# A change to a kernel

A Trainium2 kernel in raw Bass. Each change is traced through the code before it is run; then its result is given, and at the end why.

## The inputs

From the reference program:

~~~python
D_MODEL = 2048
BATCH = 1
SEQ = 256
DEPTH = 2
MIX_WIDTH = D_MODEL
A_HEAD_DIM = 64
A_WIDTH = 3 * D_MODEL // 8
A_Q_HEADS = A_WIDTH // A_HEAD_DIM
A_KV_HEADS = A_Q_HEADS // 3
A_GROUP = A_Q_HEADS // A_KV_HEADS
A_KV_WIDTH = A_KV_HEADS * A_HEAD_DIM
WINDOW = 128
ATTN_BLOCK = 128
ROPE_THETA = 500000.0
ROT_DIM = A_HEAD_DIM // 4
B_WIDTH = D_MODEL // 4
B_CONV_WIDTH = 31
C_HEAD_DIM = 128
C_HEADS = (MIX_WIDTH - A_WIDTH - B_WIDTH) // C_HEAD_DIM
C_WIDTH = C_HEADS * C_HEAD_DIM
C_CONV_WIDTH = 4
CHUNK = 64
EPS = 1e-6
MAX_POS_OFFSET = 4096
COL_SPLITS = (A_WIDTH, A_KV_WIDTH, A_KV_WIDTH, A_WIDTH,
              2 * B_WIDTH, B_WIDTH,
              3 * C_WIDTH, C_HEADS, C_HEADS, C_WIDTH)
IN_COLS = sum(COL_SPLITS)
EXPAND = 2
D_INNER = EXPAND * D_MODEL
PLE_DIM = 256
N_MIXERS = 2
POOL_WINDOWS = (2, 4, 8, 16)
N_POOL_GROUPS = len(POOL_WINDOWS)
POOL_GROUP_DIM = D_INNER // N_POOL_GROUPS
LRU_HEADS = 16
LRU_BLOCK = D_INNER // LRU_HEADS
CONV_WIDTH = 4
def setup_inputs(seed=0):
    out = dict(first_inputs(seed))
    for name, value in second_inputs(seed + 1).items():
        if name != "x":
            out[name + "_2"] = value
    return out
def setup_inputs(seed=0):
    import zlib
    import numpy as np
    out = dict(_drawn_inputs(seed))
    spreads = {}
    factors = {'norm_w': 2.894,
     'q_norm_w': 8.0,
     'k_norm_w': 8.0,
     'sinks': 18.051,
     'b_conv_b': 5.075,
     'b_ln_w': 8.0,
     'b_ln_b': 8.0,
     'b_pw_b': 6.482,
     'c_onorm_w': 5.056,
     'conv_b_2': 26.952,
     'lru_ba_2': 194.001,
     'lru_bx_2': 64.0,
     'g_ple_in_2': 32.84,
     'g_pre_2': 6.934,
     'g_post_2': 8.0,
     'pool_b_2': 8.0,
     'pool_scale_2': 8.0,
     'lru_wa_2': 4.732,
     'g_ple_out_2': 8.0}
    for name, (base, spread) in spreads.items():
        noise = np.random.default_rng([zlib.crc32(name.encode()), seed]).standard_normal(out[name].shape)
        drawn = base * np.exp(spread * noise) if base else spread * noise
        out[name] = __import__('jax').numpy.asarray(drawn.astype(out[name].dtype))
    for name, factor in factors.items():
        out[name] = (out[name] * factor).astype(out[name].dtype)
    return out
~~~

## The kernel

This version passes the check below. Parts that the changes do not touch are left out, as marked.

~~~python
import numpy as np
import concourse.bass as bass
from concourse import mybir
from contextlib import ExitStack
F32 = mybir.dt.float32
F32R = mybir.dt.float32r
I32 = mybir.dt.int32
ALU = mybir.AluOpType
ACT = mybir.ActivationFunctionType
AX = mybir.AxisListType
# ... lines 11 to 17 stand in the diff
        "chunk", "half", "norm_p", "dn_p", "cf_p", "at_p",
        "hi", "ev_a", "norm_a", "dn_a", "cf_a", "at_a", "y_a", "u_a", "step_a", "post_a",
        "lo", "ev_v", "norm_v", "dn_v", "cf_v", "at_v", "y_v", "x_v", "uc_v", "d_v", "z_v", "step_v", "post_v")
def plan():
    ch = []
    def cols(name, l, c0, n, nkt=16, step=4):
        for k in range(0, nkt, step):
            ch.append((name, l, k, min(step, nkt - k), c0, n))
    for l in range(2):
        for c in (2048, 2560):
            cols("w_in", l, c, 512, step=2 if l == 0 and c == 2048 else 4)
        cols("w_vba", l, 0, 268)
        for c in (3584, 4096, 4608, 5120):
            cols("w_in", l, c, 512)
        cols("w_in", l, 5632, 256, step=8)
        cols("w_in", l, 5900, 512)
        cols("w_in", l, 6412, 256, step=8)
        for c in (3072, 0, 512):
            cols("w_in", l, c, 512)
        cols("w_in", l, 1280, 512)
        cols("b_pw_w", l, 0, 512, nkt=4)
        cols("w_in", l, 1792, 256, step=8)
# ... lines 40 to 42 left out
        for part, gs in ((early, (0, 1)), (soon, (0, 1)), (early + soon, (2,)), (soon + late, (3,))):
            for g in gs:
                for k, n in part:
                    ch.append(("w_out", l, k, n, 512 * g, 512))
    def u(l, g, i):
        cols("w_in_2", l, 1024 * g + 512 * i, 512)
    def z(l, g, i):
        cols("w_in_2", l, 4096 + 1024 * g + 512 * i, 512)
    def o(l, g):
        for i in range(4):
            for k in (0, 4):
                ch.append(("w_out_2", l, 8 * g + k, 4, 512 * i, 512))
    def pool(g):
        for i in range(2):
            for k in (0, 4):
                ch.append(("pool_w_2", g, k, 4, 512 * i, 512))
    def gates(n):
        ch.append(("lru_w", 0, 8 * n, 8, 0, 256))
    def post(l):
        for g in range(2):
            ch.append(("w_ple_2", l, 0, 2, 1024 * g, 1024))
        for g in range(4):
            cols("w_ple_gate_2", l, 512 * g, 512)
    u(0, 0, 0), u(0, 0, 1)
    for g in range(4):
        z(0, g, 0), z(0, g, 1)
        if g > 0:
            o(0, g - 1)
# ... lines 71 to 77 stand in the diff
        if n < 7:
            z(1, n // 2, n % 2)
            u(1, (n + 1) // 2, (n + 1) % 2)
        if n in (2, 4):
            o(1, n // 2 - 1)
        gates(n)
# ... lines 84 to 86 left out
    for k in (0, 4):
        for i in range(4):
            ch.append(("w_out_2", 1, 24 + k, 4, 512 * i, 512))
    post(1)
    return ch
def const_columns():
# ... lines 93 to 111 left out
    for g, w in enumerate((2, 4, 8, 16)):
# ... lines 113 to 115 left out
CHAN = ["norm_w", "b_conv_w", "b_conv_b", "b_ln_w", "b_ln_b", "b_pw_b", "c_conv_w", "c_onorm_w", "g_pre_2",
        "pool_b_2", "pool_scale_2", "conv_w_2", "conv_b_2", "lru_ba_2", "lru_bx_2", "lru_L_2", "g_ple_in_2"]
ROW = ["q_norm_w", "k_norm_w", "sinks", "c_a_log", "c_dt_bias"]
SHAPE = {"norm_w": (2, 2048), "b_conv_w": (2, 31, 512), "b_conv_b": (2, 512), "b_ln_w": (2, 512), "b_ln_b": (2, 512),
# ... lines 120 to 123 left out
def table_order():
    first = ["eps", "norm_w", "ones", "ident", "invf", "b_conv_w", "b_conv_b", "c_conv_w", "c_a_log", "c_dt_bias"]
# ... lines 126 to 133 left out
class Signals:
    def __init__(self, nc, ctx):
        self.sem = {n: ctx.enter_context(nc.semaphore("s_" + n)) for n in SEMS}
        self.count = {}
        self.at = {}
        self.bank = {}
# ... lines 140 to 146 left out
    def to(self, name, *key):
        return self.sem[name], self.at[name, key] if self.final else 1
# ... lines 149 to 159 left out
    def wait_ge(self, sem, value):
        if self.seen.get(id(sem), 0) < value:
            self.seen[id(sem)] = value
            self.e.wait_ge(sem, value)
def rest(n):
    for _ in range(n):
        yield
# ... lines 167 to 181 left out
def program(nc, wall, tab, pos_d, pT_d, xin, xT_d, gpost_d, gplo_d, xsave, out):
    chunks = plan()
    NCH = len(chunks)
    AT, NT = column_table()
    split_at = [c for c in range(NCH) if chunks[c][0] in SPLIT]
    split_no = {c: s for s, c in enumerate(split_at)}
# ... lines 188 to 193 stand in the diff
        W = ctx.enter_context(nc.sbuf_tensor("W", [128, NRAW, SLOT], F32))
        WL = nc.alloc_sbuf_tensor_at("WL", [128, NRAW, SLOT], F32R, offset=nc.sbuf_base - 4 * NRAW * SLOT)
# ... lines 196 to 203 stand in the diff
            return nc.alloc_sbuf_tensor_at(name, shape, dt, offset=q_at + 4 * off)
        X = over("X", 10240, [128, 2, 2048])
        Y = over("Y", 0, [128, 16, 256])
        X0 = over("X0", 0, [128, 16, 256])
        SQ0 = over("SQ0", 4096, [128, 16, 256])
        O = over("O", 0, [128, 2, 2048])
# ... lines 210 to 215 left out
        PS = ctx.enter_context(nc.psum_tensor("PS", [128, 4096], F32))
        K = Signals(nc, ctx)
        up, to = K.up, K.to
        def tb(name, off=0, n=1):
            return TB[:, AT[name] + off:AT[name] + off + n]
        def tbl(name, n=128):
            return TB[:, AT[name]:AT[name] + n]
        def row(name, l):
            w = SHAPE[name][1]
            return TB[:, AT[name] + l * w:AT[name] + (l + 1) * w]
        def sc(off, n):
            assert off + n <= NQ - 4096, (off, n)
            return Q[:, 4096 + off:4096 + off + n]
        def quad(ap):
            return ap.rearrange("p (u c) -> p u c", u=4)
        def pair(ap):
# ... lines 232 to 238 stand in the diff
                return PS[:, 2048 * (g % 2) + 512 * b:2048 * (g % 2) + 512 * b + 512]
            if g in LAST_G:
                return PS[:, 1024 * (g % 4) + 512 * b:1024 * (g % 4) + 512 * b + 512]
            return PS[:, 1024 * (g % 2) + 512 * b:1024 * (g % 2) + 512 * b + 512]
        def sums(g, b, k):
            v = PS[:, 2048 * (g % 2) + 1024 * b:2048 * (g % 2) + 1024 * b + 1024]
            return v.rearrange("p (i k t) -> p i k t", i=2, k=2)[:, :, k, :]
        def sbank(*key):
            i = K.bank.get(key, 0)
            return PS[:, 2048 + 512 * i:2560 + 512 * i]
        ident, ones = tbl("ident"), tbl("ones")
        NH, NM = AT["ones"] + 128, AT["c_dt_bias"] + 12
# ... lines 251 to 261 left out
        UU, TT_, XX = sc(0, 1536), sc(1536, 1536), sc(3072, 1536)
        TC, UC, XC = TT_[:, 0:768], TT_[:, 768:1536], XX[:, 0:768]
# ... lines 264 to 275 left out
        PTH = nc.alloc_sbuf_tensor_at("PTH", [128, 2, 256], F32R, offset=q_at - 4 * 512)
        ZT = Q[:, 8192:10240].rearrange("p (i c) -> p i c", i=8)
        PU, PA, PB = (Q[:, 18432 + 1088 * k:19520 + 1088 * k].rearrange("p (i c) -> p i c", i=4) for k in range(3))
        RAWL = Q[:, 14336:15372].rearrange("p (i c) -> p i c", i=4)
        UCS = (Q[:, 15372:16396], Q[:, 20512:21536])
# ... lines 281 to 286 stand in the diff
        ng = SM[:, 672:704]
        LEVELS = (4, 8, 16, 32, 64, 128)
        def rb(n):
            return RBT[:, :].unsqueeze(1).to_broadcast([128, n, 256])
        def hl_of(n, kt):
# ... lines 292 to 299 left out
        for c, ch in enumerate(chunks):
            count[ch[0], ch[1]] = c
        za_end = {}
        for c, (name, l, k0, nk, c0, n) in enumerate(chunks):
            if name == "w_in" and c0 == 1792:
                za_end[l] = c
        out_end = [count["w_out", l] for l in range(2)]
        lru_end = max(c for c, ch in enumerate(chunks) if ch[0] == "w_in_2" and ch[1] == 1)
        pool_end = max(c for c, ch in enumerate(chunks) if ch[0] == "w_in_2" and ch[1] == 0)
        gate_end = [count["w_ple_gate_2", l] for l in range(2)]
        ple_end = count["w_ple_2", 0]
        SOON = (0, 4, 6, 10, 14)
        free_h = {}
        for c, (name, l, k0, nk, c0, n) in enumerate(chunks):
            if name == "w_out" and c0 == 1536:
                free_h[l + 1, k0] = c
        H_END = {1: out_end[0], 2: out_end[1], 3: pool_end, 4: gate_end[0], 5: lru_end}
        def sync(e, w):
# ... lines 318 to 320 left out
            for c, (name, l, k0, nk, c0, n) in enumerate(chunks):
# ... lines 322 to 326 left out
                if c >= NRAW:
                    w.wait_ge(*to("chunk", c - NRAW))
                m = nk * n
                e.dma_start(W[:, c % NRAW, 0:m], wall[off:off + 128 * m].rearrange("(p f) -> p f", p=128)).then_inc(
                    *up(f"w{c % NRAW}", c, by=16))
# ... lines 332 to 341 left out
        def tensor(e, w):
# ... lines 343 to 345 left out
            def mm(o, l, r, start=True, stop=True):
                return e.matmul(o, l, r, start=start, stop=stop, skip_group_check=True)
            def side(key, *free):
# ... lines 349 to 353 left out
                K.bank[key] = i
                return PS[:, 2048 + 512 * i:2560 + 512 * i]
            def released(g):
                before = (g - 3, g - 2) if g in (POOL_G[1], LRU_G[1]) else (g - 2,)
                if g in range(LAST_G.start, LAST_G.stop + 2):
                    before = ((LRU_G[-2], LRU_G[-2], LRU_G[-1], LRU_G[-1]) + tuple(LAST_G))[g - LAST_G.start:][:1]
# ... lines 360 to 363 left out
                if g in (POOL_G[0], LRU_G[0]):
# ... lines 365 to 367 left out
            class Group:
                def __init__(self, src, ready, ncols, mode, nk):
# ... lines 370 to 372 left out
                    self.bank = [bank(self.g, b) for b in range(4 if mode == "wide" else 2)]
                def feed(self, kts=None, col=0, half=None):
                    c = here["c"]
                    name, l, k0, nk, c0, n = chunks[c]
                    if c in split_no:
                        s = split_no[c] % NSPL
                        hi, lo = (v[:, i, 0:nk * n].rearrange("p (k n) -> p k n", k=nk)
                                  for v, i in ((WH, s), (WL, c % NRAW)))
                        w.wait_ge(*to("lo", c))
                    else:
                        raw = W[:, c % NRAW, 0:nk * n].rearrange("p (k n) -> p k n", k=nk)
                        w.wait_ge(*to(f"w{c % NRAW}", c))
                    if self.done == 0:
                        released(self.g)
                    kts = range(k0, k0 + nk) if kts is None else kts
                    for kl, kt in enumerate(kts):
# ... lines 389 to 391 left out
                        x = x if isinstance(x, tuple) else (x[:, 0], x[:, 1], x) if c in split_no else x
                        if c not in split_no:
                            passes = ((raw, x),)
                        elif self.mode == "wide":
                            passes = ((lo, x[0]), (hi, x[2].rearrange("p k t -> p (k t)")))
                        else:
                            passes = ((lo, x[0]), (hi, x[1]), (hi, x[0]))
                        for n_p, (wt, s) in enumerate(passes):
                            first = self.done == 0 and n_p == 0
                            last = self.done == self.nk - 1 and n_p == len(passes) - 1
# ... lines 402 to 415 left out
                            if end and half is None:
                                i.then_inc(*up("chunk", c))
# ... lines 418 to 424 left out
                def halves(self, l):
                    c = here["c"]
                    name, _, k0, nk, c0, n = chunks[c]
                    hi, lo = (v[:, i, 0:nk * n].rearrange("p (k n) -> p k n", k=nk)
                              for v, i in ((WH, split_no[c] % NSPL), (WL, c % NRAW)))
                    w.wait_ge(*to("lo", c))
                    for j in range(2):
# ... lines 432 to 436 left out
                        i.then_inc(*(up("chunk", c) if j else up("half", "t0", l)))
# ... lines 438 to 480 left out
            def opening(n, *steps, mode="cm"):
                def factors():
# ... lines 483 to 485 left out
                    mm(b[:, 0:256], ones, SM[:, 704:960]).then_inc(*up("norm_p", n, "rb"))
# ... lines 487 to 494 left out
            def decays(l):
# ... lines 496 to 499 left out
                mm(b[:, 16:28], ones, gs[:, 12:24], start=False).then_inc(*up("dn_p", l, "gc"))
# ... lines 501 to 507 left out
            def delta_net(l):
# ... lines 509 to 511 left out
                for k in range(6):
                    b = side(("dn", l, "ss", k), ("dn_a", l, "ln", k))
                    mm(b, ones, sq[:, 512 * k:512 * k + 512]).then_inc(*up("dn_p", l, "ss", k))
# ... lines 515 to 533 left out
                lo, hi = slice(0, 64), slice(64, 128)
# ... lines 535 to 682 left out
                for k in range(3):
                    b = side(("dn", l, "on", k), ("dn_a", l, "on", k))
                    mm(b, ones, DI[:, 512 * k:512 * k + 512]).then_inc(*up("dn_p", l, "on", k))
# ... lines 686 to 699 left out
            def attention(l):
# ... lines 701 to 748 left out
                for n in range(3):
                    b = side(("at", l, "av", n), ("at_v", l, "av", n))
                    for j in range(2):
                        for q in range(2):
                            h = 4 * n + 2 * j + q
                            o = b[64 * q:64 * q + 64, 256 * j:256 * j + 256]
                            vs = slice(64 * (h // 3), 64 * (h // 3) + 64)
                            mm(o[:, 0:128], av[:, 0, vs], s3[:, h, 0:128], start=(j == 0))
                            mm(o[:, 128:256], av[:, 0, vs], s3[:, h, 128:256], start=False, stop=False)
                            i = mm(o[:, 128:256], av[:, 1, vs], s3[:, h, 256:384], start=False)
# ... lines 759 to 809 left out
            def out_part(l, g, halves=1):
                if l == 0:
                    def ready(kt):
                        return [("y_v", "pool", g, (kt - 8 * g) // 4)]
                else:
                    def ready(kt):
                        n = 2 * g + (kt - 8 * g) // 4
                        return [("y_v", "lru", n, (kt % 4) // 2 if n == 7 else 0)]
                for hf in range(halves):
                    for i in range(4):
                        Group(lambda kt: YS[:, kt - 8 * g], ready, 512, "tm",
                              8 // halves).all()
            def pool_layer():
                assert here["g"] + 1 == POOL_G[0]
# ... lines 824 to 830 left out
                for g in range(4):
                    proj(2, 512, "wide")
                    proj(2, 512, "wide")
                    if g > 0:
                        out_part(0, g - 1)
                    for i in range(2):
                        Group(lambda kt: D[:, kt], lambda kt: [("d_v", g, kt // 4)], 512, "wide",
# ... lines 838 to 861 stand in the diff
                            i.then_inc(*up("chunk", c))
                    here["c"] += 1
                    for _ in range(4):
                        pump()
                assert here["g"] + 1 == LRU_G[0]
# ... lines 867 to 869 left out
                for n in range(8):
# ... lines 871 to 873 left out
                    if n in (2, 4):
                        out_part(1, n // 2 - 1)
                    gates(n)
                    if n == 6:
                        out_part(1, 2)
                proj(4, 512, "wide")
                out_part(1, 3, halves=2)
            def post(l, n):
# ... lines 882 to 892 left out
                g.halves(l)
# ... lines 894 to 900 left out
        def scalar(e, w):
# ... lines 902 to 904 left out
            def act(o, a, f, *sig, lag=0, **k):
                if len(past) > lag:
                    w.wait_ge(*past[-1 - lag])
                sig = sig or ("step_a",)
                e.activation(o, a, f, **k).then_inc(*up(*sig))
                past.append((K.sem[sig[0]], K.count[sig[0]]))
            def lnexp():
                e.preload_act_table_set(LNEXP)
            def high(c):
                if c >= NCH or c not in split_no:
                    return
                s, m = split_no[c], chunks[c][3] * chunks[c][5]
                w.wait_ge(*to(f"w{c % NRAW}", c))
                if s >= NSPL:
                    w.wait_ge(*to("chunk", split_at[s - NSPL]))
                e.activation(WH[:, s % NSPL, 0:m], W[:, c % NRAW, 0:m], ACT.Copy).then_inc(*up("hi", c))
            def tick(again=False):
                if not again:
                    high(here["c"] + NSPL - 1)
# ... lines 924 to 926 left out
            def group(n):
# ... lines 928 to 930 left out
                w.wait_ge(*to("chunk", here["c"] - 1))
# ... lines 932 to 941 left out
            def rstd(sid, o):
                w.wait_ge(*to("norm_v", "sum", sid))
                act(o, SM[:, 8:10], ACT.Ln, scale=1.0 / 2048, bias=tb("eps"))
                act(o, o, ACT.Exp, "norm_a", "rstd", sid, scale=-0.5, bias=0.0)
            def first_sums(dst, g, *ready):
                for r in ready:
                    w.wait_ge(*to(*r))
                for b in range(2):
                    act(dst(b), sums(g, b, 0), ACT.Copy, *(("ev_a", g) if b else ()), lag=b)
# ... lines 951 to 955 left out
            gain = {0: AT["norm_w"], 1: AT["norm_w"] + 16, 2: AT["g_pre_2"], 3: AT["g_ple_in_2"],
                    4: AT["g_pre_2"] + 16, 5: AT["g_ple_in_2"] + 16}
            def turned(n, k, dst, *name):
                w.wait_ge(*to("norm_p", n, k))
                for j in range(2):
                    act(dst[:, k + j, :], sbank("norm", n, k)[:, 256 * j:256 * j + 256], ACT.Copy,
                        "norm_a", n, *name, k + j, scale=TB[:, gain[n] + k + j:gain[n] + k + j + 1], lag=j)
            def upper(n, i):
                if n:
                    w.wait_ge(*to("chunk", H_END[n]))
                for k in (4 * i, 4 * i + 2):
                    turned(n, k, HH, "hh")
            def entry(n):
                def upper_of(k, after):
                    w.wait_ge(*to("chunk", free_h[n, after]))
# ... lines 971 to 1030 left out
            def delta_net(l):
# ... lines 1032 to 1036 left out
                for k in range(6):
                    w.wait_ge(*to("dn_p", l, "ss", k))
                    act(rn[:, 512 * k:512 * k + 512], sbank("dn", l, "ss", k), ACT.Ln, "dn_a", l, "ln", k,
                        scale=1.0, bias=tb("eps"), lag=min(k, 3))
# ... lines 1041 to 1089 left out
                for k in range(3):
                    w.wait_ge(*to("dn_p", l, "on", k))
                    act(KD[:, 512 * k:512 * k + 512], sbank("dn", l, "on", k), ACT.Ln, "dn_a", l, "on", k,
                        scale=1.0 / 128, bias=tb("eps"), lag=k)
                act(KD, KD, ACT.Exp, "dn_a", l, "onr", scale=-0.5, bias=0.0)
            def conformer(l, g):
# ... lines 1096 to 1100 left out
                for m in range(4):
                    wk = TB[:, AT["b_conv_w"] + 124 * l + 120 + m:AT["b_conv_w"] + 124 * l + 121 + m]
                    act(ACC[:, m, :], HB[:, m, 30:286], ACT.Identity, *(("cf_a", l, "acc") if m == 3 else ()),
                        scale=wk, bias=tb("b_conv_b", 4 * l + m), lag=m)
# ... lines 1105 to 1114 left out
                for m in range(4):
                    act(ACC[:, m, :], ACC[:, m, :], ACT.Silu, *(("cf_a", l, "silu") if m == 3 else ()),
                        scale=tb("b_ln_w", 4 * l + m), bias=tb("b_ln_b", 4 * l + m), lag=m)
# ... lines 1118 to 1169 left out
            def block1(l):
# ... lines 1171 to 1177 left out
                else:
                    for i in range(8):
# ... lines 1180 to 1184 left out
                        for k in (2 * i, 2 * i + 1):
                            act(HH[:, k, :], X0[:, k, :], ACT.Copy, "norm_a", 0, "hh", k,
                                scale=TB[:, gain[0] + k:gain[0] + k + 1])
# ... lines 1188 to 1204 left out
                for t in range(2):
                    act(AV[:, 256 * t:256 * t + 256], bank(g, t)[:, 0:256], ACT.Copy, *(("ev_a", g) if t else ()),
                        scale=SM[:, 10 + t:11 + t], lag=t)
# ... lines 1208 to 1218 left out
                for i in range(2):
                    g = group(4)
                    for t in range(2):
                        act(qv[:, t, 512 * i:512 * i + 512], bank(g, t), ACT.Copy, *(("ev_a", g) if t else ()),
                            scale=SM[:, 10 + t:11 + t], lag=t)
# ... lines 1224 to 1227 left out
                for k in (10, 12):
                    w.wait_ge(*to("dn_v", l, "y"))
                    act(YC[:, k - 10:k - 8, 0, :], Y[:, k:k + 2, :], ACT.Copy, "y_a", l, k, lag=k // 2 - 5)
                skip(1)
                group(2)
                def ysplit(k, lag, *ready):
                    w.wait_ge(*to(*ready))
                    act(HH[:, k:k + 2, :], Y[:, k:k + 2, :], ACT.Copy, "y_a", l, k, lag=lag)
# ... lines 1236 to 1250 left out
            def out_part(l, g, halves=1):
                for hf in range(halves):
                    for i in range(4):
                        if g == 3 and hf == halves - 1:
                            if i == 0:
                                finish(here["last"])
                                w.wait_ge(*(to("y_v", "lru", 7, 1) if l else to("y_v", "pool", 3, 1)))
                            load_gain(l, i)
                        gi = group(2 // halves)
                        if g == 0:
                            for t in range(2):
                                act(O[:, t, 512 * i:512 * i + 512], bank(gi, t), ACT.Copy,
                                    *(("ev_a", gi) if t else ()), lag=t)
                        if g == 3 and hf == halves - 1:
                            sumsq(3 + 4 * l, i, JUNK, O, ("ev_v", gi))
            def load_pt(l):
                e.dma_start(Q[:, 21760:22272], pT_d[:, 512 * l:512 * l + 512]).then_inc(*up("pT", l, by=16))
            def upper_pt(l):
                w.wait_ge(*to("pT", l))
                act(PTH[:, :, :], PT, ACT.Copy, "u_a", "pT", l)
            def load_gain(l, i):
                cs = slice(512 * i, 512 * i + 512)
                e.dma_start(GP[:, cs], gpost_d[l:l + 1, cs].to_broadcast([128, 512])).then_inc(
                    *up(f"gpost{i}", l, by=16))
            def load_last_gain(l):
                e.dma_start(GL, gplo_d[l:l + 1, :].to_broadcast([128, 2048])).then_inc(*up("gple", l, by=16))
            def pool_layer():
                def windows(g, i):
# ... lines 1279 to 1281 left out
                    if g:
                        w.wait_ge(*to("chunk", mix_end[g - 1]))
                    src = (PA, PB)[g % 2]
                    act(DH[:, 4 * i:4 * i + 4, :], src[:, :, 16:272], ACT.Copy, "u_a", "d", g, i)
# ... lines 1286 to 1305 left out
                for g in range(4):
                    if g == 1:
                        upper_pt(0)
                    for i in range(2):
# ... lines 1310 to 1312 left out
                        here["gate"] = begin(gate(ZT[:, 4 * i:4 * i + 4, :], gi, "u_a", "z", g, i))
                    if g > 0:
                        out_part(0, g - 1)
                        oend = here["c"] - 1
                    finish(here["win"])
                    for i in range(2):
# ... lines 1319 to 1321 left out
                        w.wait_ge(*to("ev_v", gi))
                        if g:
                            w.wait_ge(*to("chunk", oend))
                        act(YH[:, 4 * i:4 * i + 4, :], ZT[:, 4 * i:4 * i + 4, :], ACT.Copy, "y_a", "pool", g, i)
                    mix_end[g] = here["c"] - 1
# ... lines 1327 to 1333 stand in the diff
                        w.wait_ge(*to("y_v", "lru", n - 2, 0))
                    for k, (dst, bias) in enumerate(((LRU[n % 2][0], "lru_ba_2"), (LRU[n % 2][1], "lru_bx_2"))):
                        if k:
                            w.wait_ge(*to("chunk", gate_chunk[n]))
                        else:
                            w.wait_ge(*to("half", "gate", n))
                        for j in range(4):
                            act(dst[:, 256 * j:256 * j + 256],
                                bank(gi, 2 * k + j // 2)[:, 256 * (j % 2):256 * (j % 2) + 256], ACT.Sigmoid,
                                *((("ev_a", gi) if k else ("u_a", "r", n)) if j == 3 else ()),
                                bias=tb(bias, 4 * n + j), scale=1.0, lag=min(4 * k + j, 3))
                def chain(n):
                    parts = 2 if n == 7 else 1
                    m = 4 // parts
# ... lines 1348 to 1357 stand in the diff
                        w.wait_ge(*to("step_v", "ta", n, k))
                        act(TA[:, c_], TA[:, c_], ACT.Sqrt, "step_a", "rt", n, k)
                    yield from rest(26 if n == 6 else 20 if n == 7 else 9)
                    for k in range(parts):
                        j0 = 4 * (n % 2) + m * k
                        w.wait_ge(*to("z_v", n, k))
                        if n > 1 and k == 0 and n // 2 > 0:
                            w.wait_ge(*to("chunk", o_end[n // 2 - 1]))
                        act(YH[:, j0:j0 + m, :], ZT[:, j0:j0 + m, :], ACT.Copy, "y_a", "lru", n, k)
# ... lines 1367 to 1377 left out
                rstd(6, SM[:, 10:12])
                w.wait_ge(*to("step_v", "ng"))
                e_ = SM[:, 960:992]
                act(e_, ng, ACT.Abs)
                act(e_, e_, ACT.Exp, "step_a", "c8", scale=-1.0, bias=0.0)
# ... lines 1383 to 1389 stand in the diff
                        w.wait_ge(*to("step_v", "ig", n - 2))
                    for m in range(4):
                        i = 4 * n + m
# ... lines 1393 to 1398 stand in the diff
                        gi = group(4)
                        first_sums(lambda b: RAWL[:, 2 * b:2 * b + 2, 3:259], gi, ("uc_v", n - 1))
                    else:
                        gi = skip(2)
                    begin(first_tap(n, gi))
                load_u(0)
                ch = None
                def load_z(n):
# ... lines 1407 to 1409 left out
                    return begin(gate(ZT[:, 4 * (n % 2):4 * (n % 2) + 4, :], gi, "u_a", "lz", n))
                for n in range(8):
                    if n == 1:
                        upper_pt(1)
                    if n < 7:
                        load_z(n)
                        load_u(n + 1)
                        if ch:
                            finish(ch)
                    if n in (2, 4):
                        out_part(1, n // 2 - 1)
                        o_end[n // 2 - 1] = here["c"] - 1
                    tick()
                    gate_chunk[n] = here["c"] - 1
                    here["g"] += 1
                    evict_gates(n, here["g"] - 1)
                    if n == 7:
                        finish(ch)
                    ch = begin(chain(n))
                    if n == 6:
                        out_part(1, 2)
                        o_end[2] = here["c"] - 1
                load_z(7)
                here["last"] = ch
                out_part(1, 3, halves=2)
            def post(l, n):
                rstd(3 + 4 * l, SM[:, 12:14])
                for i in range(4):
# ... lines 1438 to 1442 left out
                    else:
                        w.wait_ge(*to("chunk", here["c"] - 1))
                    if i == 0:
                        w.wait_ge(*(to("y_v", "pool", 3, 1) if l == 0 else to("y_v", "lru", 7, 1)))
                    for t in range(2):
                        act(E[:, t, 512 * i:512 * i + 512], bank(gi, t), ACT.Copy, *(("ev_a", gi) if t else ()),
# ... lines 1449 to 1461 left out
                def sigmoid(i, t, gi):
                    cs = slice(512 * i, 512 * i + 512)
                    act(O[:, t, cs], bank(gi, t), ACT.Sigmoid, *(("ev_a", gi) if t else ("post_a", "sg", l, i)),
                        scale=SM[:, 10 + t:11 + t], bias=0.0)
# ... lines 1466 to 1480 left out
                w.wait_ge(*to("chunk", here["c"] - 1))
# ... lines 1482 to 1492 left out
        def vector(e, w):
# ... lines 1494 to 1499 left out
            def after(sig):
                sig = sig or ("step_v",)
                s = up(*sig)
                past.append((s[0], K.count[sig[0]]))
                return s
            def tt(o, a, b, op, *sig, lag=0):
                before(lag)
                e.tensor_tensor(o, a, b, op).then_inc(*after(sig))
# ... lines 1508 to 1510 left out
            def ts(o, a, s1, s2, op0, op1, *sig, lag=0):
                before(lag)
                if s2 is None:
                    e.tensor_scalar(o, a, s1, None, op0).then_inc(*after(sig))
                else:
                    e.tensor_scalar(o, a, s1, s2, op0, op1).then_inc(*after(sig))
# ... lines 1517 to 1528 left out
            def low(c):
# ... lines 1530 to 1532 left out
                w.wait_ge(*to("hi", c))
                e.tensor_tensor(WL[:, c % NRAW, 0:m], W[:, c % NRAW, 0:m], WH[:, s % NSPL, 0:m].bitcast(F32),
                                ALU.subtract).then_inc(*up("lo", c))
# ... lines 1536 to 1541 left out
            def group(n):
# ... lines 1543 to 1545 left out
                w.wait_ge(*to("chunk", here["c"] - 1))
                return here["g"] - 1
            def group_ahead(n):
                for _ in range(n - 1):
                    tick()
                w.wait_ge(*to("chunk", here["c"]))
# ... lines 1552 to 1592 left out
            def first_opening():
# ... lines 1594 to 1600 left out
                w.wait_ge(*to("chunk", here["c"] - 1))
                return here["g"] - 1
            def opening(n, sid):
# ... lines 1604 to 1620 left out
                w.wait_ge(*to("chunk", here["c"] - 1))
# ... lines 1622 to 1812 left out
            def attention(l):
# ... lines 1814 to 1846 left out
                parts = ((0, 128), (128, 384))
# ... lines 1848 to 1903 left out
            def block1(l):
# ... lines 1905 to 1945 left out
                for m in range(4):
                    stt(Y[:, 6 + m, :], bank(g, m // 2)[:, 256 * (m % 2):256 * (m % 2) + 256],
# ... lines 1948 to 1950 left out
                def add_x(i, g):
                    w.wait_ge(*to("back", l))
                    for t in range(2):
                        v = X[:, t, 512 * i:512 * i + 512]
                        tt(v, v, bank(g, t), ALU.add, *(("ev_v", g) if t else ()), lag=t)
# ... lines 1956 to 1968 left out
            def lower_pt(l):
                w.wait_ge(*to("u_a", "pT", l))
                tt(PTL[:, :, :], PT, PTH[:, :, :].bitcast(F32), ALU.subtract, "d_v", "pT", l)
            def out_part(l, g, halves=1):
                for hf in range(halves):
                    if halves == 2 and hf:
                        finish(here["last"])
                    for i in range(4):
                        final = g == 3 and hf == halves - 1
                        if final:
                            gi = group_ahead(2 // halves)
                        else:
                            gi = group(2 // halves)
                        cs = slice(512 * i, 512 * i + 512)
                        if g:
                            for t in range(2):
                                tt(O[:, t, cs], O[:, t, cs], bank(gi, t), ALU.add, *(("ev_v", gi) if t else ()), lag=t)
                        if final and i < 3:
                            low(here["c"] + NSPL - 2)
                        if final and i == 3:
                            total(3 + 4 * l)
                        if final:
                            w.wait_ge(*to("norm_a", "ss", 3 + 4 * l, i, 1))
                            w.wait_ge(*to(f"gpost{i}", l))
                            for t in range(2):
                                tt(O[:, t, cs], O[:, t, cs], GP[:, cs], ALU.mult, lag=1)
            def pool_layer():
                def windows(g, i):
# ... lines 1997 to 2006 left out
                    ts(other[:, :, 16:272], src[:, :, 16:272], 1.0 / k, None, ALU.mult, None)
                    yield
                    tt(other[:, :, 16:32], src[:, :, 16:32], tbl(f"cnt{g}", 16).unsqueeze(1).to_broadcast([128, 4, 16]),
                       ALU.mult)
                    tt(src[:, :, 16:272], other[:, :, 16:272], PU[:, :, 16:272], ALU.subtract, "d_v", "src", g, i)
                    yield
                    w.wait_ge(*to("u_a", "d", g, i))
                    tt(DL[:, 4 * i:4 * i + 4, :], src[:, :, 16:272], DH[:, 4 * i:4 * i + 4, :].bitcast(F32),
                       ALU.subtract, "d_v", g, i)
                    yield
                def scales(g, i):
                    yield from rest(4)
                    w.wait_ge(*to("u_a", "z", g, i))
                    for j in range(4 * i, 4 * i + 4):
                        ts(ZT[:, j, :], ZT[:, j, :], tb("pool_scale_2", 8 * g + j), None, ALU.mult, None, lag=j % 4)
# ... lines 2022 to 2035 left out
                for g in range(4):
# ... lines 2037 to 2041 left out
                    if g > 0:
                        out_part(0, g - 1)
                    finish(here["win"])
                    for i in range(2):
                        gi = group(2)
                        finish(here["z"])
                        for j in range(4):
                            n = 4 * i + j
                            w.wait_ge(*to("ev_a", gi))
                            stt(MIX[:, j, :], bank(gi, j)[:, 256:512], tb("pool_b_2", 8 * g + n), MIX[:, j, :],
                                ALU.add, ALU.add, lag=j)
                        tt(ZT[:, 4 * i:4 * i + 4, :], MIX, ZT[:, 4 * i:4 * i + 4, :], ALU.mult, "ev_v", gi)
                        w.wait_ge(*to("y_a", "pool", g, i))
                        tt(YL[:, 4 * i:4 * i + 4, :], ZT[:, 4 * i:4 * i + 4, :],
# ... lines 2056 to 2075 stand in the diff
                    m = 4 // parts
# ... lines 2077 to 2089 stand in the diff
                        stt(TA[:, c_], SQ2[:, c_], 1.0, TA[:, c_], ALU.add, ALU.mult)
                        ts(TA[:, c_], TA[:, c_], 0.0, None, ALU.max, None, "step_v", "ta", n, k)
                    yield from rest(16 if n == 6 else 12 if n == 7 else 5)
                    j0 = 4 * (n % 2)
                    for k, c_ in enumerate(cut):
                        w.wait_ge(*to("step_a", "rt", n, k))
                        tt(IG[:, c_], IG[:, c_], TA[:, c_], ALU.mult)
                        for j in range(m * k, m * (k + 1)):
                            js = slice(256 * j, 256 * j + 256)
                            before(j - m * k)
                            e.tensor_tensor_scan(TA[:, js], R[:, js], IG[:, js], 0.0, ALU.mult, ALU.add).then_inc(
                                *after(()))
                    yield from rest(6 if n == 7 else 0)
                    w.wait_ge(*to("u_a", "lz", n))
                    for k, c_ in enumerate(cut):
                        zv = ZT[:, j0 + m * k:j0 + m * (k + 1), :]
                        tt(zv, zv, v3(TA[:, c_]), ALU.mult, "z_v", n, k)
                    yield from rest(8 if n < 6 else 13 if n == 6 else 2)
                    for k in range(parts):
                        js = slice(j0 + m * k, j0 + m * (k + 1))
                        w.wait_ge(*to("y_a", "lru", n, k))
                        tt(YL[:, js, :], ZT[:, js, :], YH[:, js, :].bitcast(F32), ALU.subtract, "y_v", "lru", n, k)
                    yield
# ... lines 2113 to 2119 stand in the diff
                cv = begin(conv(0))
                begin(decay_rates())
                ch = None
                for n in range(8):
                    if n == 1:
                        lower_pt(1)
                    if n < 7:
# ... lines 2127 to 2130 left out
                        if ch:
                            finish(ch)
                    if n in (2, 4):
                        out_part(1, n // 2 - 1)
                    tick()
                    here["g"] += 1
                    if n == 7:
                        finish(ch)
                    ch = begin(chain(n, here["g"] - 1))
                    if n == 6:
                        out_part(1, 2)
                summed(lambda b: ZT[:, 4 + 2 * b:6 + 2 * b, :], group(4))
                here["last"] = ch
                out_part(1, 3, halves=2)
            def post(l, n):
                w.wait_ge(*to("norm_a", "rstd", 3 + 4 * l))
                for i in range(4):
                    cs = slice(512 * i, 512 * i + 512)
# ... lines 2149 to 2154 left out
                for i in range(3):
                    lower(n, i)
                    low(here["c"] + NSPL - 2)
# ... lines 2158 to 2196 left out
                for i in range(4):
                    cs = slice(512 * i, 512 * i + 512)
# ... lines 2199 to 2206 left out
            for i in range(NSPL - 1):
# ... lines 2208 to 2219 left out
        block = ctx.enter_context(nc.Block())
# ... lines 2221 to 2232 left out
def kernel(**inputs):
# ... lines 2234 to 2240 left out
    ch = plan()
# ... lines 2242 to 2244 left out
    for name, l, k0, nk, c0, n in ch:
# ... lines 2246 to 2274 left out
~~~

## The check

Each version is built for the chip and then run in the instruction-level simulator with its race detector on. The run must end, and the outputs must be finite and agree with the reference within bounds. A version can fail by a data race, a semaphore race, a deadlock, NaN or inf, wrong values, a read of memory that it has not written, or a refusal by the build. The simulator fills memory that was never written with NaN and refuses most reads of bytes that still belong to an earlier tile.

## Change 1, to the kernel above

~~~diff
--- before.py
+++ after.py
@@ -11,7 +11,7 @@
 T = 256
 NRAW = 5
 NSPL = 4
-SPLIT = ("w_in", "w_vba", "w_out", "w_in_2", "w_out_2", "w_ple_gate_2", "w_ple_2", "pool_w_2")
+SPLIT = ("w_in", "w_vba", "w_out", "w_in_2", "w_out_2", "w_ple_gate_2", "w_ple_2", "pool_w_2", "lru_w")
 SLOT = 2048
 LNEXP = "natural_log_exp_and_others"
 SEMS = ("head", "near", "tab", "pos", "xt0", "xt1", "xt2", "xt3", "xt4", "xt5", "xt6", "xt7", "w0", "w1", "w2", "w3", "w4", "saved", "back", "gpost0", "gpost1", "gpost2", "gpost3", "gple", "pT", "out",
@@ -71,7 +71,9 @@
         pool(g)
         if g < 3:
             u(0, g + 1, 0), u(0, g + 1, 1)
-    o(0, 3)
+    for k in (0, 4):
+        for i in range(4):
+            ch.append(("w_out_2", 0, 24 + k, 4, 512 * i, 512))
     post(0)
     u(1, 0, 0)
     for n in range(8):
@@ -188,6 +190,7 @@
     ctx = ExitStack()
     with ctx:
         TB = ctx.enter_context(nc.sbuf_tensor("TB", [128, NT], F32))
+        tb_at = nc.sbuf_base - 4 * NT
         SM = ctx.enter_context(nc.sbuf_tensor("SM", [128, 1056], F32))
         POSI = ctx.enter_context(nc.sbuf_tensor("POSI", [128, 8], I32))
         RBT = ctx.enter_context(nc.sbuf_tensor("RBT", [128, 256], F32))
@@ -196,8 +199,9 @@
         WH = ctx.enter_context(nc.sbuf_tensor("WH", [128, NSPL, SLOT], F32R))
         H = ctx.enter_context(nc.sbuf_tensor("H", [128, 16, 2, 256], F32R))
         HH, HL = (H[:, :, k, :] for k in range(2))
+        UL1 = ctx.enter_context(nc.sbuf_tensor("UL1", [128, 2, 256], F32R))
         QA = ctx.enter_context(nc.sbuf_tensor("QA", [128, 3584], F32))
-        NQ = 22320
+        NQ = 22304
         Q = ctx.enter_context(nc.sbuf_tensor("Q", [128, NQ], F32))
         q_at = nc.sbuf_base - 4 * NQ
         def over(name, off, shape, dt=F32):
@@ -232,7 +236,7 @@
             return ap.rearrange("p (a c) -> p a c", a=2)
         def three(ap):
             return ap[:, 0:384].rearrange("p (h c) -> p h c", h=3)
-        POOL_G, LRU_G = range(41, 80), range(89, 124)
+        POOL_G, LRU_G = range(41, 84), range(93, 128)
         LAST_G = range(LRU_G.stop, LRU_G.stop + 8)
         def bank(g, b):
             if g in POOL_G or g in LRU_G:
@@ -281,6 +285,10 @@
         ucs = [v.rearrange("p (i c) -> p i c", i=4) for v in UCS]
         LRU = (tuple(Q[:, 16396 + 1024 * k:17420 + 1024 * k] for k in range(3)),
                tuple(QA[:, 1024 * k:1024 * k + 1024] for k in range(3)))
+        u_at = tb_at + 4 * (-(-AT["b_conv_w"] // 8) * 8)
+        UH = nc.alloc_sbuf_tensor_at("UH", [128, 4, 256], F32R, offset=u_at)
+        UL = (nc.alloc_sbuf_tensor_at("UL0", [128, 2, 256], F32R, offset=u_at + 4 * 1024),
+              UL1)
         MIX = QA[:, 0:1024].rearrange("p (j t) -> p j t", j=4)
         SQ2 = Q[:, 19468:20492]
         c8 = SM[:, 640:672]
@@ -838,24 +846,26 @@
                               8).all()
                     if g < 3:
                         load_u(g + 1)
-                out_part(0, 3)
+                out_part(0, 3, halves=2)
             def lru_layer():
                 def gates(n):
                     c = here["c"]
-                    ucv = ucs[n % 2]
-                    w.wait_ge(*to(f"w{c % NRAW}", c))
-                    w.wait_ge(*to("uc_v", n))
+                    hi, lo = (v[:, i, :].rearrange("p (k n) -> p k n", k=8)
+                              for v, i in ((WH, split_no[c] % NSPL), (WL, c % NRAW)))
+                    w.wait_ge(*to("lo", c))
+                    w.wait_ge(*to("uc_v", "lo", n))
                     g = here["g"]
                     here["g"] += 1
                     released(g)
                     for k0 in (0, 4):
-                        wt = W[:, c % NRAW, :].rearrange("p (k n) -> p k n", k=8)[:, k0:k0 + 4, :]
                         for kl in range(2):
                             for h in range(2):
-                                for j in range(2):
-                                    i = mm(bank(g, k0 // 2 + h)[:, 256 * j:256 * j + 256],
-                                           wt[:, 2 * h + kl, 128 * j:128 * j + 128], ucv[:, 2 * h + kl, :],
-                                           start=(kl == 0 and j == 0), stop=(kl == 1))
+                                uh, ul = UH[:, 2 * h + kl, :], UL[h][:, kl, :]
+                                for n_p, (wt, s) in enumerate(((lo, uh), (hi, ul), (hi, uh))):
+                                    for j in range(2):
+                                        i = mm(bank(g, k0 // 2 + h)[:, 256 * j:256 * j + 256],
+                                               wt[:, k0 + 2 * h + kl, 128 * j:128 * j + 128], s,
+                                               start=(kl == 0 and n_p == 0 and j == 0), stop=(kl == 1 and n_p == 2))
                         if k0 == 0:
                             i.then_inc(*up("half", "gate", n))
                         else:
@@ -1327,7 +1337,7 @@
                     if g < 3:
                         load_u(g + 1)
                 here["last"] = None
-                out_part(0, 3)
+                out_part(0, 3, halves=2)
             def lru_layer():
                 def evict_gates(n, gi):
                     if n > 1:
@@ -1348,10 +1358,14 @@
                     cut = [slice(256 * m * k, 256 * m * (k + 1)) for k in range(parts)]
                     R, IG, TA = LRU[n % 2]
                     yield from rest(1 if n < 7 else 0)
+                    if n == 0:
+                        w.wait_ge(*to("step_v", "c8"))
                     for k, c_ in enumerate(cut):
-                        w.wait_ge(*to("step_v", "la", n, k))
-                        act(TA[:, c_], R[:, c_], ACT.Tanh, scale=-1.0, bias=0.0)
-                        act(R[:, c_], R[:, c_], ACT.Exp, scale=1.0, bias=0.0)
+                        tiles = [(slice(256 * j, 256 * j + 256), 4 * n + j) for j in range(m * k, m * k + m)]
+                        for js, i in tiles:
+                            act(TA[:, js], R[:, js], ACT.Tanh, scale=ng[:, i:i + 1], bias=0.0, lag=min(i % m, 3))
+                        for js, i in tiles:
+                            act(R[:, js], R[:, js], ACT.Exp, scale=c8[:, i:i + 1], bias=0.0, lag=m - 1)
                         act(SQ2[:, c_], R[:, c_], ACT.Square, "step_a", "sq", n, k)
                     yield from rest(6 if n < 7 else 4)
                     for k, c_ in enumerate(cut):
@@ -1383,7 +1397,7 @@
                 gate_chunk, o_end = {}, {}
                 wo = AT["conv_w_2"] + 96
                 def first_tap(n, gi):
-                    yield from rest(9)
+                    yield from rest(6)
                     w.wait_ge(*to("ev_v", gi))
                     if n > 1:
                         w.wait_ge(*to("chunk", gate_chunk[n - 2]))
@@ -1393,6 +1407,11 @@
                         act(ucs[n % 2][:, m, :], RAWL[:, m, 3:259], ACT.Identity,
                             *(("u_a", "uc", n) if m == 3 else ()), scale=TB[:, wo + i:wo + i + 1],
                             bias=tb("conv_b_2", i), lag=m)
+                    yield from rest(45 if n in (3, 5) else 13)
+                    w.wait_ge(*to("uc_v", n))
+                    if n:
+                        w.wait_ge(*to("chunk", gate_chunk[n - 1]))
+                    act(UH[:, :, :], ucs[n % 2], ACT.Copy, "u_a", "uh", n)
                     yield
                 def load_u(n):
                     if n:
@@ -2056,20 +2075,26 @@
                            YH[:, 4 * i:4 * i + 4, :].bitcast(F32), ALU.subtract, "y_v", "pool", g, i)
                     if g < 3:
                         load_u(g + 1)
-                out_part(0, 3)
+                here["last"] = None
+                out_part(0, 3, halves=2)
             def lru_layer():
                 wo = AT["conv_w_2"]
                 def conv(n):
                     ucv = ucs[n % 2]
-                    yield from rest(10)
+                    yield from rest(6)
                     w.wait_ge(*to("u_a", "uc", n))
                     for k in range(3):
-                        yield from rest(4)
+                        yield from rest(3)
                         for m in range(4):
                             i = 4 * n + m
                             wk = TB[:, wo + 32 * k + i:wo + 32 * k + i + 1]
                             stt(ucv[:, m, :], RAWL[:, m, k:k + 256], wk, ucv[:, m, :], ALU.mult, ALU.add,
                                 *(("uc_v", n) if k == 2 and m == 3 else ()), lag=3 if k else m)
+                    yield from rest(39 if n in (3, 5) else 7)
+                    w.wait_ge(*to("u_a", "uh", n))
+                    for h in range(2):
+                        tt(UL[h][:, :, :], ucv[:, 2 * h:2 * h + 2, :], UH[:, 2 * h:2 * h + 2, :].bitcast(F32),
+                           ALU.subtract, *(("uc_v", "lo", n) if h else ()), lag=h)
                 def chain(n, gi):
                     R, IG, TA = LRU[n % 2]
                     parts = 2 if n == 7 else 1
@@ -2077,13 +2102,8 @@
                     cut = [slice(256 * m * k, 256 * m * (k + 1)) for k in range(parts)]
                     UC = UCS[n % 2]
                     v3 = lambda ap: ap.rearrange("p (i c) -> p i c", i=m)
-                    w.wait_ge(*to("u_a", "r", n))
-                    for k, c_ in enumerate(cut):
-                        i = 4 * n + m * k
-                        tt(v3(R[:, c_]), v3(R[:, c_]), c8[:, i:i + m].unsqueeze(2).to_broadcast([128, m, 256]), ALU.mult,
-                           "step_v", "la", n, k, lag=k)
                     w.wait_ge(*to("ev_a", gi))
-                    tt(IG, IG, UC, ALU.mult, "step_v", "ig", n, lag=parts)
+                    tt(IG, IG, UC, ALU.mult, "step_v", "ig", n, lag=1)
                     yield from rest(5 if n < 7 else 4)
                     for k, c_ in enumerate(cut):
                         w.wait_ge(*to("step_a", "sq", n, k))
@@ -2113,7 +2133,8 @@
                 def decay_rates():
                     yield from rest(23)
                     yield from softplus(c8, ng, SM[:, 960:1056], 32, "step_a", "c8")
-                    ts(c8, c8, -8.0, None, ALU.mult, None)
+                    ts(ng, c8, 8.0, None, ALU.mult, None)
+                    ts(c8, c8, -8.0, None, ALU.mult, None, "step_v", "c8")
                 ts(ng, TB[:, AT["lru_L_2"]:AT["lru_L_2"] + 32], -1.0, None, ALU.mult, None, "step_v", "ng")
                 zero(RAWL[:, :, 0:3])
                 scaled(lambda b: RAWL[:, 2 * b:2 * b + 2, 3:259], opening(4, 6))
~~~

### Trace

**Step 1. The hunks.**
- `SPLIT` gains `"lru_w"`: gate chunks now take WH and WL slots and "hi"/"lo" counts.
- `plan()`: `o(0, 3)` becomes k-outer, still 8 chunks.
- `tb_at` is new; `UL1` adds 2048 B; `NQ` drops by 16 floats.
- `POOL_G` goes from 39 to 43 groups; `LRU_G` shifts by 4.
- `UH` (1024 columns) and `UL0` (512) lie over TB, from `b_conv_w` rounded up to 8.
- Tensor: `out_part(0, 3, halves=2)`, and `gates` in three passes.
- Scalar: halved out_part, Tanh/Exp with per-partition scales, a UH copy, new rests.
- Vector: halved out_part, UL subtractions, "la" removed, `ng` rewritten, "c8" signalled.

**Step 2. Chunk order and groups.** Tensor with `halves=2` runs 8 groups of `8 // halves` = 4 kts, in order hf, then i. The plan emits k=0 with i=0..3, then k=4 with i=0..3, so each group has one chunk of 4 kts. That is 8 groups where 4 stood, and `range(41, 84)` has 43, so `LRU_G[0]` = 84+9 = 93. All later groups move by 4, so `g % 2` and `g % 4` in `bank` are unchanged. Scalar and vector use `group(2 // halves)` = 1 chunk. The counts agree.

**Step 3. Halved accumulation in layer 0.** For hf=0, vector adds `bank(gi, t)` into O and signals "ev_v", which frees the group. For hf=1 it uses `group_ahead(1)`, adds, then scalar's `sumsq` follows on `("ev_v", gi)`. GP is loaded only when `hf == halves - 1`, after y_v pool 3,1. Does `finish(here["last"])` with None break on vector? Scalar already called it with None in this layer; vector's helper is left out, but `begin`/`finish` are used alike. The line `here["last"] = None` was added for it, so a key error is excluded.

**Step 4. Space and alignment.** Visible growth is 2048 − 64 = 1984 B. NT is not printed, so the total cannot be formed. PT ends at 22272 and PB at 21696, both below 22304. PTH sits at the last 512 columns of QA, and `LRU[1]` stops at 3072, so it is disjoint. The bound in `sc` falls to 18208; callers left out cannot be checked.

**Step 5. The TB overlay.** UH and UL0 destroy 1536 table columns. Printed order puts b_conv_w (248), b_conv_b (8), c_conv_w (144), and the c rows there; what follows is left out. The plan runs both `w_in` layers before any `w_in_2`, so the named constants are dead when UH is first written in the LRU layer. Whether the LRU constants `conv_w_2`, `conv_b_2`, `lru_ba_2` lie beyond column 1536 rests on unseen lines. No printed line puts them inside.

**Step 6. Gate matmuls.** A chunk has 8·256 = 2048 floats, a full slot. Old weights were `[k0:k0+4][2h+kl]`; new are `k0 + 2 * h + kl`, the same tile. Operands lo, hi, UH and UL are all F32R. Per bank `k0//2 + h`, start is set only at kl=0, n_p=0, j=0. The Trainium skill's PSUM page says that clears bits over the whole bank, so j=1 with start False overwrites and the later passes add. The last matmul of each k0 carries the increment, and TensorE completes in program order. Products lo·uh, hi·ul and hi·uh are the three needed.

**Step 7. Weight slots.** `high(c)` waits for "w", then for `split_at[s - NSPL]`; `low` writes WL over W, and the tensor engine waits `to("lo", c)`. W is refilled after chunk c−5. Gate ticks exist on both engines, so high and low are issued for them through the same path as other split chunks.

**Step 8. UH and UL handshake.** For n=1: vector signals uc_v 1, scalar waits it and `gate_chunk[0]`, then copies UH; vector waits u_a uh 1 and writes both UL halves; tensor waits `to("uc_v", "lo", n)`. WAR of UL against gates 0 goes through scalar's chunk wait and the uh signal. The key `("lo", n)` differs from `(n,)`, and both count on one vector semaphore.

**Step 9. Do the rests make a cycle, or read `gate_chunk` too early?** The rest grows by 32 for n in (3, 5), where out_part puts 8 extra chunks, so about 4 steps per chunk is implied (the tick body is left out). Scalar: 6+13 = 19 steps, about tick 5; vector: uc_v at 6+9 = 15, tick 4; its uh wait at 22, tick 6. Where no `out_part` comes between, first_tap(n+1) starts one tick before gates n, so `gate_chunk[n]` exists by tick 5; gates n+1 are at tick 10. For n=3: scalar 51, tick 13, vector 54, tick 14; gates 2 at tick 9, gates 3 at 18. For n=7: gates 6, then 8 out chunks, then gates 7, so tick 5 and 6 fit. For n=0 there are 8 ticks before gates 0. The order uc, uc_v, uh, lo holds each time.

**Step 10. Removed "la" waits.** The vector wait on u_a r and scalar wait on "la" went away. Tanh n writes TA; who orders it after vector's reading of TA in n−2? Scalar's chain n−2 waited `to("z_v", n, k)` before its YH copy and was finished earlier. SQ2 is shared by successive chains: Square n follows the finished scalar chain n−1, whose z_v wait comes after vector's stt on SQ2. R in n−2 is covered by `to("y_v", "lru", n - 2, 0)` in evict_gates. Vector reads R only after "rt". Those orders survive.

**Step 11. Lags.** For m=4, Tanh lags are 0,1,2,3, each reaching the action before the first Tanh. Exp lag 3 reaches Tanh of the same tile, so the write of R follows its read. For n=7, m=2, i=28,29: lags 0,1, Exp lag 1. Square has lag 0. IG's `lag=1` leaves the last vector action open; IG was filled by scalar (ev_a), and UC's last stt precedes the uh wait and UL pair, so nothing it touches is still being written.

**Step 12. Decay values.** Previously R became r·c8, with Tanh of −R and Exp of R. Now Tanh(ng·r) with ng = 8·softplus and Exp(c8·r), c8 = −8·softplus: equal. `ng` is overwritten after softplus consumed it, and scalar's Abs of it preceded the "c8" signal on step_a that softplus takes. Scalar waits `to("step_v", "c8")` at n=0 only; later chains follow in order. The old vector code read c8 at the start of chain 0, so its emission there came first, and no cycle is added.

**Step 13. Buffers ucs.** First_tap(n) rewrites `ucs[n % 2]` after ig n−2 and gate_chunk[n−2]. The UL reads of n−2 are earlier on vector than ig n−2, and the UH copy of n−2 is behind the `gate_chunk[n−2]` wait, since gates n−2 waited for lo, and lo for uh. Closed.

**Step 14. Weighing.** No printed line leads to a fault. The riskiest new access is UH over TB, whose later readers depend on the left-out table order; next is the rest timing. UH's reuse is closed by `w.wait_ge(*to("chunk", gate_chunk[n - 1]))`. The forecast is a pass, with a read of an overwritten constant, or a refusal for space, as the remaining doubt.

Verdict before the run: it passes the check (chance of passing: 73 in 100).

### Result

The version passed the check. It also gave the right result on a Trainium2 chip.

## Why change 1 passed

A near version read memory that it had not written, or went out of bounds:

~~~text
RuntimeError: Attempt to read data for sbuf tensor PTH_60 (id: 26) accessed memory that's potentially conflicting with
  - UL1_63 (line 291, 
~~~

From that version to this one:

~~~diff
--- before.py
+++ after.py
@@ -200,7 +200,7 @@
         H = ctx.enter_context(nc.sbuf_tensor("H", [128, 16, 2, 256], F32R))
         HH, HL = (H[:, :, k, :] for k in range(2))
+        UL1 = ctx.enter_context(nc.sbuf_tensor("UL1", [128, 2, 256], F32R))
         QA = ctx.enter_context(nc.sbuf_tensor("QA", [128, 3584], F32))
-        qa_at = nc.sbuf_base - 4 * 3584
-        NQ = 22320
+        NQ = 22304
         Q = ctx.enter_context(nc.sbuf_tensor("Q", [128, NQ], F32))
         q_at = nc.sbuf_base - 4 * NQ
@@ -289,5 +289,5 @@
         UH = nc.alloc_sbuf_tensor_at("UH", [128, 4, 256], F32R, offset=u_at)
         UL = (nc.alloc_sbuf_tensor_at("UL0", [128, 2, 256], F32R, offset=u_at + 4 * 1024),
-              nc.alloc_sbuf_tensor_at("UL1", [128, 2, 256], F32R, offset=qa_at + 4 * 3072))
+              UL1)
         MIX = QA[:, 0:1024].rearrange("p (j t) -> p j t", j=4)
         SQ2 = Q[:, 19468:20492]
~~~

The place where the near version broke was the home of `UL1`. The gate passes read `UL[h][:, kl, :]`, so for h=1 all 512 columns must stay intact from vector's subtraction until the gate matmuls end. The near version put it with `offset=qa_at + 4 * 3072`, which is columns 3072 to 3583 of the 3584-column `QA`. `PTH` is allocated at `q_at - 4 * 512`; as `Q` follows `QA`, that is the same last 512 columns. `PTH` is written by `upper_pt(1)` when n == 1 in the LRU layer and is read by `lower_pt(1)`; the operands of the matmuls in `post(1)`, which would be its later reader, are left out. `UL1` is rewritten for every n. The message names exactly this pair: a read of `PTH` conflicting with `UL1`; it is cut before it shows which read.

This version closes it with `UL1 = ctx.enter_context(nc.sbuf_tensor("UL1", [128, 2, 256], F32R))`, storage of its own, paid for in part by `NQ = 22304`: 2048 B added, 64 B returned. `UH` and `UL0` still lie over the table from `b_conv_w` on; that those constants are dead by then rests on the table order, left out in part, and on the run.

The trace in hindsight. The forecast was right. Step 4 comes nearest to the deciding fact: it places `PTH` at "the last 512 columns of QA" but compares it only with `LRU[1]`, not with `UL1`, whose own allocation it merely counts as growth. Step 14 picked "UH over TB" as the riskiest access; the near version's fault was `UL1` over `PTH`. Steps 3, 5, 7 and 9 rested on left-out helpers, table order or tick bodies; step 9's four steps per chunk is inferred. The run settles the doubts over space, the overwritten constants and the rest timing for this version.

To carry over. When a change adds a scratch tensor whose contents are rewritten every loop trip, compare its byte range with every tensor placed by offset, such as `PTH`, and check whether the other tensor's write-to-last-read span crosses the loop.
